# A change to a kernel

A Trainium2 kernel in Tile for eight cores. Each change is traced through the code before it is run; then its result is given, and at the end why.

## The inputs

From the reference program:

~~~python
D_MODEL = 2048
BATCH = 1
SEQ = 1024
DEPTH = 1
PLE_DIM = 256
D_MIX = D_MODEL
D_GLA = D_MIX // 2
D_SB = D_MIX - D_GLA
GLA_HEADS = 4
GLA_DK = (D_GLA // 2) // GLA_HEADS
GLA_DV = D_GLA // GLA_HEADS
GLA_GATE_RANK = 16
GLA_TAU = 16.0
GLA_CHUNK = 64
SB_HEADS = 8
SB_DH = D_SB // SB_HEADS
SB_BLOCK = 128
EPS = 1e-6
GLA_QK = GLA_HEADS * GLA_DK
SPLITS = [GLA_QK, GLA_QK, D_GLA, D_GLA, GLA_GATE_RANK, D_SB, D_SB, D_SB, D_SB]
D_IN = sum(SPLITS)
kernel_name = "hybrid_gla_stickbreaking_parallel_heads"
_drawn_inputs = setup_float32
def setup_float32(seed: int = 0) -> dict:
    key = jax.random.key(0)
    ks = jax.random.split(key, 12)
    f32 = jnp.float32
    x = jax.random.normal(ks[0], (BATCH, SEQ, D_MODEL), f32)
    p = jax.random.normal(ks[1], (DEPTH, BATCH, SEQ, PLE_DIM), f32)
    g_pre = 1.0 + 0.02 * jax.random.normal(ks[2], (DEPTH, D_MODEL), f32)
    w_in = jax.random.normal(ks[3], (DEPTH, D_MODEL, D_IN), f32) * D_MODEL ** -0.5
    w_a2 = jax.random.normal(ks[4], (DEPTH, GLA_GATE_RANK, GLA_QK), f32) * GLA_GATE_RANK ** -0.5
    b_a = 0.1 * jax.random.normal(ks[5], (DEPTH, GLA_QK), f32)
    g_gla_head = 1.0 + 0.02 * jax.random.normal(ks[6], (DEPTH, GLA_DV), f32)
    w_out = jax.random.normal(ks[7], (DEPTH, D_MIX, D_MODEL), f32) * D_MIX ** -0.5
    g_post = 1.0 + 0.02 * jax.random.normal(ks[8], (DEPTH, D_MODEL), f32)
    w_ple_gate = jax.random.normal(ks[9], (DEPTH, D_MODEL, D_MODEL), f32) * D_MODEL ** -0.5
    b_ple_gate = 0.02 * jax.random.normal(ks[10], (DEPTH, D_MODEL), f32)
    w_ple_proj = jax.random.normal(ks[11], (DEPTH, PLE_DIM, D_MODEL), f32) * PLE_DIM ** -0.5
    return {"x": x, "p": p, "g_pre": g_pre, "w_in": w_in, "w_a2": w_a2, "b_a": b_a,
            "g_gla_head": g_gla_head, "w_out": w_out, "g_post": g_post,
            "w_ple_gate": w_ple_gate, "b_ple_gate": b_ple_gate, "w_ple_proj": w_ple_proj}
def setup_float32(seed=0):
    import zlib
    import numpy as np
    out = dict(_drawn_inputs(seed))
    spreads = {}
    factors = {}
    for name, (base, spread) in spreads.items():
        noise = np.random.default_rng([zlib.crc32(name.encode()), seed]).standard_normal(out[name].shape)
        drawn = base * np.exp(spread * noise) if base else spread * noise
        out[name] = __import__('jax').numpy.asarray(drawn.astype(out[name].dtype))
    for name, factor in factors.items():
        out[name] = (out[name] * factor).astype(out[name].dtype)
    return out
def setup_inputs():
    return {k: jnp.asarray(v).astype(jnp.bfloat16) for k, v in setup_float32(0).items()}
~~~

## The kernel

This version passes the check below.

~~~python
import concourse.bass as bass
from concourse import mybir
from concourse.kernels.custom_comms.mesh import (
    tile_mesh_alltoall_device,
)
from concourse.libnrt import CoreAddress, get_dma_mask_from_physical, logical_to_physical_core_id
from contextlib import ExitStack
F32 = mybir.dt.float32
BF = mybir.dt.bfloat16
ACT = mybir.ActivationFunctionType
OP = mybir.AluOpType
GROUPS = [list(range(8))]
P = 128
EPS = 1e-6
KB = 1024
CL = 1e17
def input_shard_spec():
    return {
        "x": (None, ("core_a", "core_b", "hbm"), None),
        "p": (None, None, ("core_a", "core_b", "hbm"), None),
        "w_a2": (None, None, ("core_a", "core_b")),
        "b_a": (None, ("core_a", "core_b")),
        "g_gla_head": (None, "hbm"),
    }
def kernel(tc, ins, outs):
    with ExitStack() as es:
        build(tc, ins, outs, es)
def route(arm, dst):
    base = arm.logical - arm.logical % 8
    phys = logical_to_physical_core_id(base + dst, arm.node_id_4)
    to = CoreAddress.from_physical(phys)
    return to.pnc, to.rid, get_dma_mask_from_physical(arm.pa.phys % 128, phys % 128)
def route_in(arm, src, dst):
    base = arm.logical - arm.logical % 8
    a = logical_to_physical_core_id(base + src, arm.node_id_4)
    b = logical_to_physical_core_id(base + dst, arm.node_id_4)
    return get_dma_mask_from_physical(a % 128, b % 128)
class Filler:
    def __init__(self):
        self.q = []
    def add(self, g):
        self.q.append(g)
    def run(self, n):
        while n > 0 and self.q:
            try:
                next(self.q[0])
                n -= 1
            except StopIteration:
                self.q.pop(0)
    def drain(self):
        self.run(10 ** 9)
    def drain_first(self, k):
        left = len(self.q) - k
        while len(self.q) > max(left, 0):
            try:
                next(self.q[0])
            except StopIteration:
                self.q.pop(0)
def build(tc, ins, outs, es):
    nc = tc.nc
    x, p_in, w_in = ins["x"], ins["p"], ins["w_in"]
    out = outs[0]
    pid = nc.sync.partition_id()
    head = pid // 2
    const = es.enter_context(tc.tile_pool(name="const", bufs=1))
    big = es.enter_context(tc.tile_pool(name="big", bufs=1))
    att = es.enter_context(tc.tile_pool(name="att", bufs=1))
    work = es.enter_context(tc.tile_pool(name="work", bufs=2))
    mmp = es.enter_context(tc.tile_pool(name="mm", bufs=4, space=bass.MemoryType.PSUM))
    zzp = es.enter_context(tc.tile_pool(name="zz", bufs=2, space=bass.MemoryType.PSUM))
    trp = es.enter_context(tc.tile_pool(name="tr", bufs=1, space=bass.MemoryType.PSUM))
    pop = es.enter_context(tc.tile_pool(name="po", bufs=1, space=bass.MemoryType.PSUM))
    def mm(w=512, name="mm"):
        return mmp.tile([P, w], F32, name=name, tag="mm")
    wr = w_in[0].rearrange("(k p) c -> p k c", p=P)
    def wload(dst, off, k0=0, k1=16):
        nc.sync.dma_start(out=dst[:, k0:k1, :], in_=wr[:, k0:k1, bass.ds(off, dst.shape[-1])])
    wG = big.tile([P, 16, 128], BF, name="wG", offset=32 * KB)
    wsg = big.tile([P, 16, 128], BF, name="wsg", offset=36 * KB)
    wC = big.tile([P, 16, 128], BF, name="wC", offset=40 * KB)
    wqk = big.tile([P, 16, 256], BF, name="wqk", offset=44 * KB)
    wA = big.tile([P, 16, 128], BF, name="wA", offset=52 * KB)
    wB = big.tile([P, 16, 128], BF, name="wB", offset=56 * KB)
    xown = big.tile([P, 2048], BF, name="xown", offset=61 * KB)
    pieces = [(0, 2), (2, 2), (4, 4), (8, 4), (12, 4)]
    xs = [big.tile([P, nk, P], BF, name=f"xs{j}", offset=69 * KB + k0 * 256) for j, (k0, nk) in enumerate(pieces)]
    xq = [big.tile([P, 8, nk * P], BF, name=f"xq{j}", offset=2 * k0 * KB) for j, (k0, nk) in enumerate(pieces)]
    where = {k0 + i: (j, i) for j, (k0, nk) in enumerate(pieces) for i in range(nk)}
    nc.sync.dma_start(out=xown[:, 0:512], in_=x[0, :, 0:512])
    gprow = const.tile([16, P], BF, name="gprow")
    nc.scalar.dma_start(out=gprow[:], in_=ins["g_pre"][0].rearrange("(k p) -> k p", p=P))
    nc.scalar.dma_start(out=xown[:, 512:2048], in_=x[0, :, 512:2048])
    wlr = big.tile([P, 16, 16], BF, name="wlr", offset=115 * KB)
    wa2 = const.tile([16, P], BF, name="wa2")
    nc.scalar.dma_start(out=wa2[:], in_=ins["w_a2"][0])
    ba = const.tile([P, 1], BF, name="ba")
    nc.scalar.dma_start(out=ba[:], in_=ins["b_a"][0].rearrange("(p o) -> p o", o=1))
    def wpiece(k0, k1):
        wload(wG, head * P + (pid % 2) * 512, k0, k1)
        wload(wB, pid * P + 1024, k0, k1)
        wload(wA, pid * P + 5136, k0, k1)
    wpiece(0, 2)
    nc.sync.dma_start(out=wlr[:], in_=wr[:, :, 3072:3088])
    ident = const.tile([P, P], BF, name="ident")
    ones_pp = const.tile([P, P], BF, name="ones_pp")
    nc.gpsimd.memset(ones_pp[:], 1.0)
    zreg = nc.gpsimd.to_reg(0.0)
    nc.gpsimd.affine_select(ident[:], ones_pp[:], [[-1, P]], OP.is_equal, zreg, base=0, channel_multiplier=1)
    mhalf = const.tile([P, 4], F32, name="mhalf")
    nc.gpsimd.memset(mhalf[:], -0.5)
    onesf = big.tile([P, P], F32, name="onesf", offset=112 * KB)
    nc.gpsimd.memset(onesf[:], 1.0)
    pen0 = work.tile([P, P], BF, name="pen0", bufs=1)
    nc.gpsimd.memset(pen0[:], -1e30)
    pen = const.tile([P, P], BF, name="pen")
    nc.gpsimd.affine_select(pen[:], pen0[:], [[1, P]], OP.is_ge, zreg, base=0, channel_multiplier=-1)
    keep = const.tile([P, P], BF, name="keep")
    nc.gpsimd.affine_select(keep[:], ones_pp[:], [[1, P]], OP.is_ge, zreg, base=0, channel_multiplier=-1)
    zeros = const.tile([P, 1], BF, name="zeros")
    nc.gpsimd.memset(zeros[:], 0.0)
    cmask = const.tile([P, 4, P], BF, name="cmask")
    nc.gpsimd.memset(cmask[:], 1.0)
    nc.gpsimd.memset(cmask[:, :, 0:1], 0.0)
    S = att.tile([P, 8, P], BF, name="S")
    nc.gpsimd.memset(S[:], 0.0)
    vsb = att.tile([P, 8, P], BF, name="vsb")
    vg = att.tile([P, 8, P], BF, name="vg")
    gateg = att.tile([P, 8, P], BF, name="gateg")
    scale = float(128 ** -0.5)
    def pow_rstd(dst, ssq, n, width, name):
        r = work.tile([P, width], F32, name=name)
        nc.vector.tensor_scalar(r[:], ssq, 1.0 / n, EPS, OP.mult, OP.add)
        nc.gpsimd.tensor_tensor(dst, r[:], mhalf[:, 0:width], OP.pow)
    es.enter_context(tc.manual_schedule(engines={mybir.EngineType.PE, mybir.EngineType.SP}))
    warm = mm(512, "warm")
    def keep_warm(n):
        for _ in range(n):
            nc.tensor.matmul(warm[:].rearrange("p (r t) -> p r t", r=4), ones_pp[:], ones_pp[:].unsqueeze(1).broadcast_to([P, 4, P]), start=True, stop=True)
    keep_warm(3)
    gT = trp.tile([P, 16], BF, name="gTp", tag="tr")
    nc.tensor.transpose(gT[:], gprow[:], ident[0:16, 0:16])
    gpre = const.tile([P, 16], BF, name="gpre")
    sx = work.tile([P, 2], F32, name="sx")
    junk = big.tile([P, 2048], BF, name="junk", offset=117 * KB)
    rrs = big.tile([P, 129], F32, name="rrs", offset=113 * KB)
    rra = att.tile([P, 8, 129], F32, name="rra")
    lro = big.tile([16, P], BF, name="lro", offset=114 * KB)
    lrT = big.tile([16, 8, P], BF, name="lrT", offset=145 * KB)
    lrp = []
    cb = ExitStack()
    cc = cb.enter_context(tc.collective(replica_groups=GROUPS, shared_outs=[t[:] for t in xq] + [rra[:], lrT[:]], sems=7))
    mb = ExitStack()
    mb.enter_context(tc.manual_schedule(engines={mybir.EngineType.Activation, mybir.EngineType.DVE, mybir.EngineType.Pool}))
    gate_t = const.tile([1, 8], BF, name="gate_t")
    def x_send(j):
        cc.remote_dma_broadcast_einops(xq[j][:], xs[j][:].rearrange("p k t -> p (k t)"), remote_sem=cc.sems[j], repeat="R p f -> S p R f")
    for j, (k0, nk) in enumerate(pieces):
        tp = (zzp, zzp, trp, pop, zzp)[j].tile([P, nk, P], BF, name="tp", tag=("zz", "zz", "tr", "po", "zz")[j])
        for k in range(nk):
            nc.tensor.transpose(tp[:, k, :], xown[:, (k0 + k) * P:(k0 + k + 1) * P], ident[:])
        if j == 0:
            nc.vector.tensor_copy(gpre[:], gT[:])
        nc.vector.tensor_tensor(xs[j][:], tp[:], gpre[:, k0:k0 + nk].unsqueeze(2).broadcast_to([P, nk, P]), OP.mult)
        if j < 3:
            x_send(j)
        if j in (0, 2):
            nc.sync.dma_start(out=gate_t[0:1, 2 * j:2 * j + 2], in_=xs[j][0:1, 0, 0:2])
            wpiece(2 + j, 4 + 2 * j)
    nc.scalar.activation(junk[:, 0:512], xown[:, 0:512], ACT.Square, accum_out=sx[:, 0:1])
    nc.scalar.activation(junk[:, 512:2048], xown[:, 512:2048], ACT.Square, accum_out=sx[:, 1:2])
    sx1 = work.tile([P, 1], F32, name="sx1")
    nc.vector.reduce_sum(sx1[:], sx[:], axis=mybir.AxisListType.X)
    pow_rstd(rrs[:, 128:129], sx1[:], 2048, 1, "pre")
    for j in range(3):
        cc.wait_inc(cc.sems[j], 16, acquire=[xq[j][:]])
    def lr_mm(a, b):
        if not lrp:
            lrp.append(trp.tile([16, P], F32, name="lrp", tag="tr"))
        for k in range(a, b):
            j, kk = where[k]
            nc.tensor.matmul(lrp[0][:], wlr[:, k, :], xs[j][:, kk, :], start=(k == 0), stop=(k == 15))
    def row_scale():
        dg = big.tile([P, P], F32, name="dg", offset=116 * KB)
        nc.vector.tensor_scalar(dg[:], ident[:], rrs[:, 128:129], None, OP.mult)
        rr_ps = pop.tile([P, P], F32, name="rr", tag="po")
        nc.tensor.matmul(rr_ps[:], onesf[:], dg[:], start=True, stop=True)
        nc.vector.tensor_copy(rrs[:, 0:128], rr_ps[:])
        nc.vector.tensor_tensor(lro[:], lrp[0][:], rrs[0:16, 0:128], OP.mult)
        cc.remote_dma_broadcast_einops(rra[:], rrs[:], remote_sem=cc.sems[5], repeat="R p f -> S p R f")
        cc.remote_dma_broadcast_einops(lrT[:], lro[:], remote_sem=cc.sems[6], repeat="R p f -> S p R f")
        x_send(3)
        x_send(4)
        nc.sync.dma_start(out=gate_t[0:1, 6:8], in_=lro[0:1, 0:2])
        wpiece(8, 12)
        wpiece(12, 16)
        for j in range(3, 5):
            cc.wait_inc(cc.sems[j], 16, acquire=[xq[j][:]])
        cc.wait_inc(cc.sems[5], 16, acquire=[rra[:]])
        cc.wait_inc(cc.sems[6], 16, acquire=[lrT[:]])
    def xl(i, k):
        j, kk = where[k]
        return xq[j][:, i, kk * P:(kk + 1) * P]
    def xr(n, k):
        j, kk = where[k]
        return xq[j][:, 4 * n:4 * n + 4, kk * P:(kk + 1) * P]
    def projN(wt, i, width):
        ps = mm(width, "psN")
        for k in range(16):
            nc.tensor.matmul(ps[:], xl(i, k), wt[:, k, :], start=(k == 0), stop=(k == 15))
        return ps
    def genT(wt, c0, n, evac):
        ps = mm(512, "psT")
        for k in range(16):
            nc.tensor.matmul(ps[:].rearrange("p (r t) -> p r t", r=4), wt[:, k, c0:c0 + P], xr(n, k), start=(k == 0), stop=(k == 15))
            if k % 4 == 3 and k < 15:
                yield
        evac(ps, slice(n * 512, (n + 1) * 512))
        yield
    def allof(g):
        for _ in g:
            pass
    qT = big.tile([P, 1024], BF, name="qT", offset=147 * KB)
    kT = big.tile([P, 1024], BF, name="kT", offset=149 * KB)
    sgT = big.tile([P, 1024], BF, name="sgT", offset=137 * KB)
    mine = big.tile([P, 1024], BF, name="mine", offset=143 * KB)
    gqk = big.tile([P, 2, 1024], BF, name="gqk", offset=157 * KB)
    def ev_q(ps, sl):
        nc.scalar.copy(qT[:, sl], ps[:])
    def rows(sl):
        return rra[:, sl.start // P:sl.stop // P, 0:128]
    def t4(ap):
        return ap.rearrange("p (r t) -> p r t", r=4)
    def cols(h):
        return rra[:, 4 * h:4 * h + 4, 128:129].broadcast_to([P, 4, P])
    def ev_k(ps, sl):
        nc.vector.tensor_tensor(t4(kT[:, sl]), t4(ps[:]), rows(sl), OP.mult)
    def ev_sg(ps, sl):
        u = work.tile([P, 512], BF, name="usg", tag="h1")
        nc.vector.tensor_tensor(t4(u[:]), t4(ps[:]), rows(sl), OP.mult)
        sg = work.tile([P, 512], BF, name="sgs", tag="h2", bufs=1)
        nc.scalar.activation(sg[:], u[:], ACT.Sigmoid)
        nc.vector.tensor_tensor(sgT[:, sl], u[:], sg[:], OP.mult)
    ba32 = const.tile([P, 1], F32, name="ba32")
    nc.vector.tensor_copy(ba32[:], ba[:])
    IT = 1.0 / 16.0
    B = big.tile([P, 8, P], F32, name="B", offset=139 * KB)
    dec = att.tile([P, 8, 1], F32, name="dec")
    ei = att.tile([P, 8, P], BF, name="ei")
    e0 = att.tile([P, 8, P], BF, name="e0")
    eq = att.tile([P, 8, P], BF, name="eq")
    ek = [att.tile([P, 8, (s + 1) * 32], BF, name=f"ek{s}") for s in range(4)]
    def g2(w, name):
        return big.tile([P, 4, w], F32, name=name, tag="g2", bufs=10, offset=109 * KB)
    def decay_a(n):
        cs = slice(n * 4, (n + 1) * 4)
        pa = trp.tile([P, 512], F32, name="pa", tag="tr")
        nc.tensor.matmul(pa[:], wa2[:], lrT[:, cs, :].rearrange("p c t -> p (c t)"), start=True, stop=True)
        a1, a2 = g2(P, "a1"), g2(P, "a2")
        f1, f2 = (t[:].rearrange("p c t -> p (c t)") for t in (a1, a2))
        nc.scalar.activation(f2, pa[:], ACT.Abs, bias=ba32[:, 0:1])
        nc.vector.tensor_scalar(f1, pa[:], ba32[:, 0:1], 0.0, OP.add, OP.min)
        nc.scalar.activation(f2, f2, ACT.Exp, scale=-1.0)
        nc.scalar.activation(f2, f2, ACT.Ln, bias=1.0)
        nc.vector.tensor_tensor(f1, f1, f2, OP.subtract)
        nc.vector.tensor_tensor_scan(B[:, cs, :].rearrange("p c t -> p (c t)"), cmask[:].rearrange("p c t -> p (c t)"), f1, 0.0, OP.mult, OP.add)
    def decay_b(n):
        cs = slice(n * 4, (n + 1) * 4)
        Bn = B[:, cs, :]
        nc.scalar.activation(dec[:, cs, :], Bn[:, :, P - 1:P], ACT.Exp, scale=IT)
        nc.scalar.activation(ei[:, cs, :], Bn, ACT.Exp, scale=IT)
        d0 = g2(P, "d0")
        eng = nc.vector if n == 0 else nc.gpsimd
        eng.tensor_tensor(d0[:], Bn[:, :, P - 1:P].broadcast_to([P, 4, P]), Bn, OP.subtract)
        nc.scalar.activation(e0[:, cs, :], d0[:], ACT.Exp, scale=IT)
        dq = g2(P, "dq")
        for s in range(4):
            ref = Bn[:, :, s * 32 + 15:s * 32 + 16].broadcast_to([P, 4, 32])
            nc.vector.tensor_tensor(dq[:, :, s * 32:(s + 1) * 32], Bn[:, :, s * 32:(s + 1) * 32], ref, OP.subtract)
        nc.scalar.activation(eq[:, cs, :], dq[:], ACT.Exp, scale=IT)
        nc.vector.tensor_scalar(eq[:, cs, :], eq[:, cs, :], CL, None, OP.min)
        for s in range(4):
            wdt = (s + 1) * 32
            ref = Bn[:, :, s * 32 + 15:s * 32 + 16].broadcast_to([P, 4, wdt])
            dk = g2(wdt, "dk")
            eng.tensor_tensor(dk[:], ref, Bn[:, :, 0:wdt], OP.subtract)
            e = ek[s][:, cs, :]
            nc.scalar.activation(e, dk[:], ACT.Exp, scale=IT)
            nc.vector.tensor_scalar(e[:, :, s * 32:wdt], e[:, :, s * 32:wdt], CL, None, OP.min)
    pT = const.tile([P, 2, P], BF, name="pT")
    def p_trans():
        tp = trp.tile([P, 2, P], BF, name="tpp", tag="tr")
        for k in range(2):
            nc.tensor.transpose(tp[:, k, :], pin[:, k * P:(k + 1) * P], ident[:])
        nc.scalar.copy(pT[:], tp[:])
    nc.scalar.preload_act_table_set("natural_log_exp_and_others")
    rsp = const.tile([P, 8, 1], F32, name="rsp")
    rsn = const.tile([P, 8, 1], F32, name="rsn")
    psA = [mm(512, f"psA{h}") for h in range(2)]
    psG = [mm(512, f"psG{h}") for h in range(2)]
    psB = [zzp.tile([P, 512], F32, name="psB", tag="zz") for _ in range(2)]
    def stream(k):
        st, sp = k == 0, k == 15
        for n in range(2):
            nc.tensor.matmul(psG[n][:].rearrange("p (r t) -> p r t", r=4), wG[:, k, :], xr(n, k), start=st, stop=sp)
        for w_, ps in ((wB, psB), (wA, psA)):
            for i in range(8):
                nc.tensor.matmul(ps[i // 4][:, (i % 4) * P:(i % 4 + 1) * P], xl(i, k), w_[:, k, :], start=(st and i % 4 == 0), stop=sp, skip_group_check=True)
    lr_mm(0, 4)
    stream(0)
    lr_mm(4, 16)
    row_scale()
    mb.close()
    cb.close()
    wload(wqk[:, :, 0:128], pid * P + 3088)
    wload(wqk[:, :, 128:256], pid * P + 4112)
    wload(wsg, pid * P + 6160)
    wload(wC, pid * P + 2048)
    ghead = const.tile([P, P], BF, name="ghead")
    nc.sync.dma_start(out=ghead[:], in_=ins["g_gla_head"][0:1, :].broadcast_to([P, P]))
    pin = const.tile([P, 256], BF, name="pin")
    nc.sync.dma_start(out=pin[:], in_=p_in[0, 0])
    bple = const.tile([4, 512], BF, name="bple")
    nc.sync.dma_start(out=bple[:], in_=ins["b_ple_gate"][0].rearrange("(n c) -> n c", n=4))
    wple = big.tile([P, 2, 2048], BF, name="wple", offset=65 * KB)
    nc.sync.dma_start(out=wple[:], in_=ins["w_ple_proj"][0].rearrange("(k p) c -> p k c", p=P))
    wov = ins["w_out"][0].rearrange("(k p) c -> p k c", p=P)
    wos = [big.tile([P, 2048], BF, name=f"wos{k}", offset=(77 + 4 * k) * KB) for k in range(8)]
    for k in range(8):
        nc.sync.dma_start(out=wos[k][:], in_=wov[:, 8 + k, :])
    with tc.collective(replica_groups=GROUPS, shared_outs=[gqk[:]], sems=1, stream="gqk") as cc:
        for k in range(1, 16):
            stream(k)
            if k == 6:
                decay_a(0)
            if k == 8:
                decay_a(1)
                decay_b(0)
                decay_b(1)
                nc.vector.tensor_scalar(rsp[:], rra[:, :, 128:129], scale, None, OP.mult)
                nc.vector.tensor_scalar(rsn[:], rra[:, :, 128:129], -scale, None, OP.mult)
        for n in range(2):
            nc.vector.tensor_tensor(t4(mine[:, n * 512:(n + 1) * 512]), t4(psG[n][:]), rra[:, 4 * n:4 * n + 4, 0:128], OP.mult)
        for h in range(2):
            nc.vector.tensor_tensor(vsb[:, 4 * h:4 * h + 4, :], t4(psA[h][:]), cols(h), OP.mult)
        for h in range(2):
            nc.vector.tensor_tensor(vg[:, 4 * h:4 * h + 4, :], t4(psB[h][:]), cols(h), OP.mult)
        gq = genT(wqk, 0, 0, ev_q)
        next(gq)
        p_trans()
        for arm in tc.SwitchCoreId([mybir.EngineType.Pool], n=512):
            me = arm.logical % 8
            par = me % 2
            pnc, rid, mask = route(arm, me ^ 1)
            cc.remote_dma(gqk[:, par, :], mine[:], remote_sem=cc.sems[0], pid=pnc, routing_id=rid, dma_engine_mask=mask)
            nc.gpsimd.tensor_copy(gqk[:, par, :], mine[:])
            cc.wait_inc(cc.sems[0], bin(route_in(arm, me ^ 1, me)).count("1"), acquire=[gqk[:, 1 - par, :]])
    allof(gq)
    allof(genT(wqk, 128, 0, ev_k))
    def genC(h):
        ps = mm(512, "psC")
        p4 = ps[:].rearrange("p (i d) -> p i d", i=4)
        for i in range(4):
            for k in range(16):
                nc.tensor.matmul(p4[:, i, :], xl(4 * h + i, k), wC[:, k, :], start=(k == 0), stop=(k == 15))
            if i < 3:
                yield
        u = work.tile([P, 4, P], BF, name="uc", bufs=1)
        nc.vector.tensor_tensor(u[:], p4, cols(h), OP.mult)
        sg = work.tile([P, 4, P], BF, name="sgc", tag="h2", bufs=1)
        nc.scalar.activation(sg[:], u[:], ACT.Sigmoid)
        nc.vector.tensor_tensor(u[:], u[:], ghead[:].unsqueeze(1).broadcast_to([P, 4, P]), OP.mult)
        nc.vector.tensor_tensor(gateg[:, 4 * h:4 * h + 4, :], u[:], sg[:], OP.mult)
        yield
    pws = []
    def p_proj():
        pw = big.tile([P, 2048], BF, name="pw", offset=157 * KB)
        pws.append(pw)
        for n in range(4):
            ps = (trp, pop, zzp, zzp)[n].tile([P, 512], F32, name="pw_ps", tag=("tr", "po", "zz", "zz")[n])
            for k in range(2):
                nc.tensor.matmul(ps[:], pT[:, k, :], wple[:, k, n * 512:(n + 1) * 512], start=(k == 0), stop=(k == 1))
            nc.scalar.copy(pw[:, n * 512:(n + 1) * 512], ps[:])
    osb = big.tile([P, 8, P], BF, name="osb", offset=135 * KB)
    ws, kaps = {}, {}
    def sb_z(i):
        n = (i + 1) * P
        lq = qT[:, i * P:(i + 1) * P]
        kap = big.tile([P, 1024], F32, name="kap", tag="f4", bufs=2, offset=109 * KB)
        beta = big.tile([P, 1024], BF, name="beta", tag="b2", bufs=2, offset=117 * KB)
        for b in range(0, n, 512):
            e = min(n, b + 512)
            z = zzp.tile([P, 512], F32, name="z", tag="zz")
            last = e == n
            nc.tensor.matmul(z[:, 0:e - b], lq, kT[:, b:e], start=True, stop=not last, skip_group_check=True)
            if last:
                nc.tensor.matmul(z[:, n - P - b:n - b], ident[:], pen[:], start=False, stop=True, skip_group_check=True)
            nc.scalar.activation(kap[:, b:e], z[:, 0:e - b], ACT.Sigmoid, scale=rsn[:, i, :])
            nc.scalar.activation(beta[:, b:e], z[:, 0:e - b], ACT.Sigmoid, scale=rsp[:, i, :])
        R = big.tile([P, 1026], BF, name="R", tag="R", offset=125 * KB)
        nc.gpsimd.memset(R[:, n + 1:n + 2], 1.0)
        nc.vector.tensor_tensor_scan(R[:, 1:n + 1][:, ::-1], kap[:, 0:n][:, ::-1], zeros[:, 0:1].broadcast_to([P, n]), 1.0, OP.mult, OP.add)
        w = big.tile([P, 1024], BF, name="w", tag=f"w{i % 2}", offset=(128 if i % 2 else 155) * KB)
        nc.vector.tensor_tensor(w[:, 0:n], beta[:, 0:n], R[:, 2:n + 2], OP.mult)
        ws[i] = w
    wTs = {}
    def sb_t(i):
        w = ws.pop(i)
        tp = trp.tile([P, 8, P], BF, name="tpw", tag="tr")
        for j in range(i + 1):
            nc.tensor.transpose(tp[:, j, :], w[:, j * P:(j + 1) * P], ident[:])
        wT = big.tile([P, 8, P], BF, name="wT", tag="c2", bufs=2, offset=121 * KB)
        nc.scalar.copy(wT[:, 0:i + 1, :], tp[:, 0:i + 1, :])
        wTs[i] = wT
    def sb_pv(i):
        wT = wTs.pop(i)
        po = pop.tile([P, P], F32, name="po", tag="po")
        for j in range(i + 1):
            nc.tensor.matmul(po[:], vsb[:, j, :], wT[:, j, :], start=(j == 0), stop=(j == i))
        if i in (2, 3, 6, 7):
            nc.scalar.copy(osb[:, i, :], po[:])
        else:
            nc.vector.tensor_tensor(osb[:, i, :], po[:], sgT[:, i * P:(i + 1) * P], OP.mult)
    q3 = gqk[:, 0, :].rearrange("p (c t) -> p c t", c=8)
    k3 = gqk[:, 1, :].rearrange("p (c t) -> p c t", c=8)
    ksT = att.tile([P, 8, P], BF, name="ksT")
    stb = big.tile([P, 8, P], BF, name="stb", offset=132 * KB + 512)
    def gla_mults():
        nc.vector.tensor_tensor(e0[:], k3, e0[:], OP.mult)
        nc.vector.tensor_tensor(eq[:], q3, eq[:], OP.mult)
        for s in range(4):
            wdt = (s + 1) * 32
            nc.vector.tensor_tensor(ek[s][:], k3[:, :, 0:wdt], ek[s][:], OP.mult)
        nc.vector.tensor_tensor(ei[:], q3, ei[:], OP.mult)
    def gla_gen():
        tp = trp.tile([P, 8, P], BF, name="tpk", tag="tr")
        for c in range(8):
            nc.tensor.transpose(tp[:, c, :], e0[:, c, :], ident[:])
        nc.scalar.copy(ksT[:], tp[:])
        yield
        stp = None
        for c in range(7):
            if c % 4 == 0:
                pk = mm(512, "pk")
                for d in range(c, min(c + 4, 7)):
                    nc.tensor.matmul(pk[:, (d % 4) * P:(d % 4 + 1) * P], ksT[:, d, :], vg[:, d, :], start=True, stop=True)
            pkc = pk[:, (c % 4) * P:(c % 4 + 1) * P]
            stc = work.tile([P, P], F32, name="stc", bufs=3)
            if c == 0:
                nc.vector.tensor_copy(stc[:], pkc)
            else:
                nc.vector.scalar_tensor_tensor(stc[:], stp[:], dec[:, c, 0:1], pkc, OP.mult, OP.add)
            nc.gpsimd.tensor_copy(stb[:, c, :], stc[:])
            stp = stc
            if c == 3:
                yield
        yield
        for hh in range(2):
            S_ps = mm(512, "S_ps")[:].rearrange("p (c j) -> p c j", c=4)
            cs = slice(hh * 4, hh * 4 + 4)
            for s in range(4):
                wdt = (s + 1) * 32
                for c in range(4):
                    cc = hh * 4 + c
                    nc.tensor.matmul(S_ps[0:wdt, c, s * 32:wdt], ek[s][:, cc, :], eq[:, cc, s * 32:wdt], start=True, stop=True)
            for s in range(4):
                wdt = (s + 1) * 32
                if s:
                    nc.scalar.copy(S[0:s * 32, cs, s * 32:wdt], S_ps[0:s * 32, :, s * 32:wdt])
                nc.vector.tensor_tensor(S[s * 32:wdt, cs, s * 32:wdt], S_ps[s * 32:wdt, :, s * 32:wdt],
                                        keep[s * 32:wdt, s * 32:wdt].unsqueeze(1).broadcast_to([32, 4, 32]), OP.mult)
            yield
        yield from gla_out()
    og = big.tile([P, 8, 130], BF, name="og", offset=130 * KB)
    ssg = work.tile([P, 8, 1], F32, name="ssg", bufs=1)
    def gla_out():
        for hh in range(2):
            cs = slice(hh * 4, hh * 4 + 4)
            po = mm(512, "pog") if hh == 0 else pop.tile([P, 512], F32, name="pog1", tag="po")
            po = po[:].rearrange("p (c j) -> p c j", c=4)
            for c4 in range(4):
                c = hh * 4 + c4
                nc.tensor.matmul(po[:, c4, :], S[:, c, :], vg[:, c, :], start=True, stop=(c == 0))
                if c:
                    nc.tensor.matmul(po[:, c4, :], ei[:, c, :], stb[:, c - 1, :], start=False, stop=True)
            for c4 in range(4):
                c = hh * 4 + c4
                junk2 = work.tile([P, P], BF, name="junk2")
                if c4 < 3:
                    nc.scalar.activation(junk2[:], po[:, c4, :], ACT.Square, scale=scale, accum_out=ssg[:, c, :])
                else:
                    t = work.tile([P, P], BF, name="junk3", bufs=1)
                    nc.vector.tensor_scalar(t[:], po[:, c4, :], scale, None, OP.mult)
                    nc.vector.scalar_tensor_tensor(junk2[:], t[:], 1.0, t[:], OP.mult, OP.mult, accum_out=ssg[:, c, :])
            nc.vector.scalar_tensor_tensor(og[:, cs, 0:128], po, scale, gateg[:, cs, :], OP.mult, OP.mult)
            nc.vector.tensor_copy(og[:, cs, 128:129], ssg[:, cs, :])
            nc.vector.tensor_tensor(og[:, cs, 129:130], ssg[:, cs, :], og[:, cs, 128:129], OP.subtract)
            yield
    rsb = att.tile([P, 8, P], BF, name="rsb")
    rg = att.tile([P, 8, 130], BF, name="rg")
    wog = [None] * 8
    gof = [44, 48, 52, 56, 73, 151, 147, 32]
    def load_wog(*ks):
        for k in ks:
            wog[k] = big.tile([P, 2048], BF, name=f"wog{k}", offset=gof[k] * KB)
            nc.sync.dma_start(out=wog[k][:], in_=wov[:, k, :])
    wgv = ins["w_ple_gate"][0].rearrange("(k p) c -> p k c", p=P)
    wgs = [None] * 16
    def load_wg(k, off):
        wgs[k] = big.tile([P, 2048], BF, name=f"wg{k}", offset=off)
        nc.sync.dma_start(out=wgs[k][:], in_=wgv[:, k, :])
    load_wog(4, 5, 2, 3, 7)
    load_wg(0, 139 * KB)
    load_wg(1, 143 * KB)
    gla_mults()
    F = Filler()
    F.add(genT(wqk, 0, 1, ev_q))
    F.add(genT(wqk, 128, 1, ev_k))
    for n in range(2):
        F.add(genT(wsg, 0, n, ev_sg))
    for h in range(2):
        F.add(genC(h))
    G = gla_gen()
    plan = ("z3 f2 g z2 f2 t3 f2 g v3 t2 f2 k v2 z7 f2 g z6 f2 t7 f1 z5 f1 g v7 t6 f1 z4 f1 v6 t5 f1 m g v5 t4 f1 z1 f1 v4 z0 t1 f1 v1 g t0 f1 v0")
    for ev in plan.split():
        op, n = ev[0], int(ev[1:] or 0)
        if op == "z":
            sb_z(n)
            if n == 0:
                load_wog(6)
        elif op == "t":
            sb_t(n)
        elif op == "v":
            sb_pv(n)
        elif op == "f":
            F.run(n)
        elif op == "g":
            next(G, None)
        elif op == "k":
            load_wog(0, 1)
        elif op == "m":
            load_wg(2, 36 * KB)
            for c in (2, 6):
                of = osb[:, c:c + 2, :].rearrange("p c t -> p (c t)")
                nc.vector.tensor_tensor(of, of, sgT[:, c * P:(c + 2) * P], OP.mult)
    tile_mesh_alltoall_device(tc, rsb[:], osb[:], replica_groups=GROUPS)
    gpost = big.tile([P, 2048], BF, name="gpost", offset=135 * KB)
    nc.sync.dma_start(out=gpost[:], in_=ins["g_post"][0:1, :].broadcast_to([P, 2048]))
    F.drain()
    load_wg(3, 40 * KB)
    for _ in G:
        pass
    tile_mesh_alltoall_device(tc, rg[:], og[:], replica_groups=GROUPS)
    load_wg(4, 130 * KB + 512)
    for k in range(8):
        load_wg(5 + k, 4 * k * KB)
    for k in range(3):
        load_wg(13 + k, (109 + 4 * k) * KB)
    gTt = att.tile([P, 8, P], BF, name="gTt")
    mix = [mm(512, f"mix{n}") for n in range(4)]
    def mixS(k):
        for n in range(4):
            nc.tensor.matmul(mix[n][:], rsb[:, k, :], wos[k][:, n * 512:(n + 1) * 512], start=(k == 0), stop=False)
    for k in range(7):
        mixS(k)
    sq = work.tile([P, 4], F32, name="sq4")
    nc.vector.reduce_sum(sq[:], rg[:, :, 128:130].rearrange("p (h two) o -> p h two o", two=2), axis=mybir.AxisListType.XY)
    rh = work.tile([P, 4], F32, name="rh")
    pow_rstd(rh[:], sq[:], 256, 4, "hd")
    diag = work.tile([P, 4, P], BF, name="diag", bufs=1)
    for h in range(4):
        nc.vector.tensor_scalar(diag[:, h, :], ident[:], rh[:, h:h + 1], None, OP.mult)
    for h in range(2):
        tg = zzp.tile([P, 4, P], F32, name="tg", tag="zz")
        for k in range(4):
            kk = h * 4 + k
            nc.tensor.matmul(tg[:, k, :], rg[:, kk, 0:128], diag[:, kk // 2, :], start=True, stop=True)
        if h == 0:
            nc.vector.tensor_copy(gTt[:, 0:4, :], tg[:])
        else:
            nc.scalar.copy(gTt[:, 4:8, :], tg[:])
    mixS(7)
    s4 = work.tile([P, 4], F32, name="s4")
    tms = []
    for n in range(4):
        sl = slice(n * 512, (n + 1) * 512)
        for k in range(8):
            nc.tensor.matmul(mix[n][:], gTt[:, k, :], wog[k][:, sl], start=False, stop=(k == 7))
        jk = work.tile([P, 512], BF, name="jk", tag="h2", bufs=1)
        nc.scalar.activation(jk[:], mix[n][:], ACT.Square, accum_out=s4[:, n:n + 1])
        tm = big.tile([P, 512], F32, name=f"tm{n}", offset=(113 + 8 + 2 * n) * KB)
        nc.vector.tensor_tensor(tm[:], mix[n][:], gpost[:, sl], OP.mult)
        tms.append(tm)
    p_proj()
    s1 = work.tile([P, 1], F32, name="s1")
    nc.vector.reduce_sum(s1[:], s4[:], axis=mybir.AxisListType.X)
    rp = work.tile([P, 1], F32, name="rp")
    pow_rstd(rp[:], s1[:], 2048, 1, "post")
    h_sb = big.tile([P, 2048], BF, name="h_sb", offset=44 * KB)
    hT = big.tile([P, 16, P], BF, name="hT", offset=48 * KB)
    every = big.tile([P, 8, 2048], BF, name="every", offset=77 * KB)
    y = every[:, 0, :]
    spans = [(0, 512), (512, 512), (1024, 448), (1472, 320), (1792, 256)]
    ga = [mm(w, f"ga{n}") for n, (c0, w) in enumerate(spans) if n < 4]
    def gate_bias(n):
        c0, w = spans[n]
        c = c0
        while c < c0 + w:
            e = min(c0 + w, (c // 512 + 1) * 512)
            b = c // 512
            nc.tensor.matmul(ga[n][:, c - c0:e - c0], ident[0:4, b:b + 1].broadcast_to([4, P]), bple[:, c - b * 512:e - b * 512],
                             start=(c == c0), stop=False, skip_group_check=True)
            c = e
    def gate_mm(n, k):
        c0, w = spans[n]
        nc.tensor.matmul(ga[n][:], hT[:, k, :], wgs[k][:, c0:c0 + w], start=False, stop=(k == 15), skip_group_check=True)
    def gate_out(n):
        c0, w = spans[n]
        sl = slice(c0, c0 + w)
        sgm = work.tile([P, w], BF, name="sgm", tag="h1")
        nc.scalar.activation(sgm[:], ga[n][:], ACT.Sigmoid)
        t2 = work.tile([P, w], BF, name="t2", tag="t2")
        nc.vector.tensor_tensor(t2[:], sgm[:], pws[0][:, sl], OP.mult)
        nc.vector.tensor_tensor(y[:, sl], t2[:], h_sb[:, sl], OP.add)
    def h_chunk(n):
        sl = slice(n * 512, (n + 1) * 512)
        nc.vector.scalar_tensor_tensor(h_sb[:, sl], tms[n][:], rp[:, 0:1], xown[:, sl], OP.mult, OP.add)
        tp = zzp.tile([P, 4, P], BF, name="tph", tag="zz")
        for k in range(4):
            nc.tensor.transpose(tp[:, k, :], h_sb[:, n * 512 + k * P:n * 512 + (k + 1) * P], ident[:])
        nc.scalar.copy(hT[:, n * 4:(n + 1) * 4, :], tp[:])
    ov = out[0].rearrange("(r p) f -> p r f", p=P)
    with tc.collective(replica_groups=GROUPS, shared_outs=[every[:, 1:8, :]], sems=5) as cc:
        for n in range(4):
            gate_bias(n)
        h_chunk(0)
        h_chunk(1)
        for k in range(4):
            gate_mm(0, k)
        h_chunk(2)
        for k in range(4, 8):
            gate_mm(0, k)
        h_chunk(3)
        for k in range(8, 16):
            gate_mm(0, k)
        gate_out(0)
        for n in range(1, 5):
            if n == 4:
                ga.append(zzp.tile([P, spans[4][1]], F32, name="ga4", tag="zz"))
                gate_bias(4)
            for k in range(16):
                gate_mm(n, k)
            gate_out(n)
        for arm in tc.SwitchCoreId([mybir.EngineType.Pool, mybir.EngineType.SP], n=512):
            me = arm.logical % 8
            if not me:
                cc.wait_entry_barrier(synchronizes=[every[:, 1:8, :]])
            got = sum(bin(route_in(arm, r, 0)).count("1") for r in range(1, 8))
            for n, (c0, w) in enumerate(spans):
                sl = slice(c0, c0 + w)
                if me:
                    pnc, rid, mask = route(arm, 0)
                    cc.remote_dma(every[:, me, sl], y[:, sl], remote_sem=cc.sems[n], pid=pnc, routing_id=rid, dma_engine_mask=mask)
                else:
                    cc.wait_inc(cc.sems[n], got, acquire=[every[:, 1:8, sl]])
                    nc.sync.dma_start(out=ov[:, :, sl], in_=every[:, :, sl])
~~~

## The check

Each version is built for the chip and then run in the instruction-level simulator with its race detector on. The run must end, and the outputs must be finite and agree with the reference within bounds. A version can fail by a data race, a semaphore race, a deadlock, NaN or inf, wrong values, a read of memory that it has not written, or a refusal by the build. The simulator fills memory that was never written with NaN and refuses most reads of bytes that still belong to an earlier tile. Tile gives a tile its slot at its first write; tiles of one tag take their slots in the order in which the code first writes them, while other ready work may be reordered; a deadlock over slots is found when the kernel is built. The race detector takes semaphore waits and drains, with what follows from them, as order. Queue order serves between TensorE's matmuls and transposes, except in the row-tile case below; on another engine it does not order a compute instruction's write after an earlier compute instruction's read, whatever the distance. It also counts as data races, when nothing orders them, two engines on one PSUM bank and 32-partition quadrant, reads included; two matmuls from different row tiles of one tiling mode into one bank and quadrant; and two Pool instructions in which different Q7 cores both read or both write the same 16 partitions, the cores being counted from each operand's start partition. A wait on an engine's compute instruction covers its earlier compute instructions. Most reads of SBUF or PSUM bytes last written under another tensor's name are refused, padding included.

## Change 1, to the kernel above

~~~diff
--- before.py
+++ after.py
@@ -80,27 +80,24 @@
     wC = big.tile([P, 16, 128], BF, name="wC", offset=40 * KB)
     wqk = big.tile([P, 16, 256], BF, name="wqk", offset=44 * KB)
     wA = big.tile([P, 16, 128], BF, name="wA", offset=52 * KB)
-    wB = big.tile([P, 16, 128], BF, name="wB", offset=56 * KB)
+    wB = big.tile([P, 16, 144], BF, name="wB", offset=56 * KB)
     xown = big.tile([P, 2048], BF, name="xown", offset=61 * KB)
     pieces = [(0, 2), (2, 2), (4, 4), (8, 4), (12, 4)]
     xs = [big.tile([P, nk, P], BF, name=f"xs{j}", offset=69 * KB + k0 * 256) for j, (k0, nk) in enumerate(pieces)]
     xq = [big.tile([P, 8, nk * P], BF, name=f"xq{j}", offset=2 * k0 * KB) for j, (k0, nk) in enumerate(pieces)]
     where = {k0 + i: (j, i) for j, (k0, nk) in enumerate(pieces) for i in range(nk)}
     nc.sync.dma_start(out=xown[:, 0:512], in_=x[0, :, 0:512])
+    nc.sync.dma_start(out=xown[:, 512:2048], in_=x[0, :, 512:2048])
     gprow = const.tile([16, P], BF, name="gprow")
     nc.scalar.dma_start(out=gprow[:], in_=ins["g_pre"][0].rearrange("(k p) -> k p", p=P))
-    nc.scalar.dma_start(out=xown[:, 512:2048], in_=x[0, :, 512:2048])
-    wlr = big.tile([P, 16, 16], BF, name="wlr", offset=115 * KB)
-    wa2 = const.tile([16, P], BF, name="wa2")
-    nc.scalar.dma_start(out=wa2[:], in_=ins["w_a2"][0])
-    ba = const.tile([P, 1], BF, name="ba")
-    nc.scalar.dma_start(out=ba[:], in_=ins["b_a"][0].rearrange("(p o) -> p o", o=1))
     def wpiece(k0, k1):
         wload(wG, head * P + (pid % 2) * 512, k0, k1)
-        wload(wB, pid * P + 1024, k0, k1)
+        wload(wB[:, :, 0:128], pid * P + 1024, k0, k1)
+        nc.sync.dma_start(out=wB[:, k0:k1, 128:144], in_=wr[:, k0:k1, 3072:3088])
         wload(wA, pid * P + 5136, k0, k1)
     wpiece(0, 2)
-    nc.sync.dma_start(out=wlr[:], in_=wr[:, :, 3072:3088])
+    wa2 = const.tile([16, P], BF, name="wa2")
+    ba = const.tile([P, 1], BF, name="ba")
     ident = const.tile([P, P], BF, name="ident")
     ones_pp = const.tile([P, P], BF, name="ones_pp")
     nc.gpsimd.memset(ones_pp[:], 1.0)
@@ -144,11 +141,10 @@
     junk = big.tile([P, 2048], BF, name="junk", offset=117 * KB)
     rrs = big.tile([P, 129], F32, name="rrs", offset=113 * KB)
     rra = att.tile([P, 8, 129], F32, name="rra")
-    lro = big.tile([16, P], BF, name="lro", offset=114 * KB)
-    lrT = big.tile([16, 8, P], BF, name="lrT", offset=145 * KB)
-    lrp = []
+    lrT = big.tile([16, 1024], BF, name="lrT", offset=145 * KB)
+    lr = att.tile([P, 8, 16], BF, name="lr")
     cb = ExitStack()
-    cc = cb.enter_context(tc.collective(replica_groups=GROUPS, shared_outs=[t[:] for t in xq] + [rra[:], lrT[:]], sems=7))
+    cc = cb.enter_context(tc.collective(replica_groups=GROUPS, shared_outs=[t[:] for t in xq] + [rra[:]], sems=6))
     mb = ExitStack()
     mb.enter_context(tc.manual_schedule(engines={mybir.EngineType.Activation, mybir.EngineType.DVE, mybir.EngineType.Pool}))
     gate_t = const.tile([1, 8], BF, name="gate_t")
@@ -161,42 +157,37 @@
         if j == 0:
             nc.vector.tensor_copy(gpre[:], gT[:])
         nc.vector.tensor_tensor(xs[j][:], tp[:], gpre[:, k0:k0 + nk].unsqueeze(2).broadcast_to([P, nk, P]), OP.mult)
-        if j < 3:
+        if j < 4:
             x_send(j)
-        if j in (0, 2):
-            nc.sync.dma_start(out=gate_t[0:1, 2 * j:2 * j + 2], in_=xs[j][0:1, 0, 0:2])
-            wpiece(2 + j, 4 + 2 * j)
+        if j == 1:
+            nc.sync.dma_start(out=gate_t[0:1, 0:2], in_=xs[1][0:1, 0, 0:2])
+            wpiece(2, 4)
+            nc.sync.dma_start(out=wa2[:], in_=ins["w_a2"][0])
+            nc.sync.dma_start(out=ba[:], in_=ins["b_a"][0].rearrange("(p o) -> p o", o=1))
+        if j == 3:
+            nc.sync.dma_start(out=gate_t[0:1, 2:4], in_=xs[3][0:1, 0, 0:2])
+            wpiece(4, 8)
+            wpiece(8, 12)
+    keep_warm(8)
     nc.scalar.activation(junk[:, 0:512], xown[:, 0:512], ACT.Square, accum_out=sx[:, 0:1])
     nc.scalar.activation(junk[:, 512:2048], xown[:, 512:2048], ACT.Square, accum_out=sx[:, 1:2])
     sx1 = work.tile([P, 1], F32, name="sx1")
     nc.vector.reduce_sum(sx1[:], sx[:], axis=mybir.AxisListType.X)
     pow_rstd(rrs[:, 128:129], sx1[:], 2048, 1, "pre")
+    dg = big.tile([P, P], F32, name="dg", offset=116 * KB)
+    nc.vector.tensor_scalar(dg[:], ident[:], rrs[:, 128:129], None, OP.mult)
     for j in range(3):
         cc.wait_inc(cc.sems[j], 16, acquire=[xq[j][:]])
-    def lr_mm(a, b):
-        if not lrp:
-            lrp.append(trp.tile([16, P], F32, name="lrp", tag="tr"))
-        for k in range(a, b):
-            j, kk = where[k]
-            nc.tensor.matmul(lrp[0][:], wlr[:, k, :], xs[j][:, kk, :], start=(k == 0), stop=(k == 15))
+    x_send(4)
+    wpiece(12, 16)
     def row_scale():
-        dg = big.tile([P, P], F32, name="dg", offset=116 * KB)
-        nc.vector.tensor_scalar(dg[:], ident[:], rrs[:, 128:129], None, OP.mult)
-        rr_ps = pop.tile([P, P], F32, name="rr", tag="po")
+        rr_ps = trp.tile([P, P], F32, name="rr", tag="tr")
         nc.tensor.matmul(rr_ps[:], onesf[:], dg[:], start=True, stop=True)
         nc.vector.tensor_copy(rrs[:, 0:128], rr_ps[:])
-        nc.vector.tensor_tensor(lro[:], lrp[0][:], rrs[0:16, 0:128], OP.mult)
         cc.remote_dma_broadcast_einops(rra[:], rrs[:], remote_sem=cc.sems[5], repeat="R p f -> S p R f")
-        cc.remote_dma_broadcast_einops(lrT[:], lro[:], remote_sem=cc.sems[6], repeat="R p f -> S p R f")
-        x_send(3)
-        x_send(4)
-        nc.sync.dma_start(out=gate_t[0:1, 6:8], in_=lro[0:1, 0:2])
-        wpiece(8, 12)
-        wpiece(12, 16)
         for j in range(3, 5):
             cc.wait_inc(cc.sems[j], 16, acquire=[xq[j][:]])
         cc.wait_inc(cc.sems[5], 16, acquire=[rra[:]])
-        cc.wait_inc(cc.sems[6], 16, acquire=[lrT[:]])
     def xl(i, k):
         j, kk = where[k]
         return xq[j][:, i, kk * P:(kk + 1) * P]
@@ -251,10 +242,20 @@
     ek = [att.tile([P, 8, (s + 1) * 32], BF, name=f"ek{s}") for s in range(4)]
     def g2(w, name):
         return big.tile([P, 4, w], F32, name=name, tag="g2", bufs=10, offset=109 * KB)
+    def decay_tl(n):
+        tl = (trp if n == 0 else zzp).tile([16, 512], BF, name="tl", tag=("tr", "zz")[n])
+        sl = slice(n * 512, (n + 1) * 512)
+        for i in range(4):
+            nc.tensor.transpose(tl[:, i * P:(i + 1) * P], lr[:, n * 4 + i, :], ident[:])
+        if n == 0:
+            nc.vector.tensor_copy(lrT[:, sl], tl[:])
+        else:
+            nc.scalar.copy(lrT[:, sl], tl[:])
     def decay_a(n):
+        sl = slice(n * 512, (n + 1) * 512)
         cs = slice(n * 4, (n + 1) * 4)
-        pa = trp.tile([P, 512], F32, name="pa", tag="tr")
-        nc.tensor.matmul(pa[:], wa2[:], lrT[:, cs, :].rearrange("p c t -> p (c t)"), start=True, stop=True)
+        pa = mm(512, "pa")
+        nc.tensor.matmul(pa[:], wa2[:], lrT[:, sl], start=True, stop=True)
         a1, a2 = g2(P, "a1"), g2(P, "a2")
         f1, f2 = (t[:].rearrange("p c t -> p (c t)") for t in (a1, a2))
         nc.scalar.activation(f2, pa[:], ACT.Abs, bias=ba32[:, 0:1])
@@ -297,28 +298,29 @@
     rsn = const.tile([P, 8, 1], F32, name="rsn")
     psA = [mm(512, f"psA{h}") for h in range(2)]
     psG = [mm(512, f"psG{h}") for h in range(2)]
-    psB = [zzp.tile([P, 512], F32, name="psB", tag="zz") for _ in range(2)]
+    psB = [zzp.tile([P, 3, 144], F32, name="psB", tag="zz") for _ in range(2)] + [pop.tile([P, 3, 144], F32, name="psB2", tag="po")]
     def stream(k):
         st, sp = k == 0, k == 15
         for n in range(2):
             nc.tensor.matmul(psG[n][:].rearrange("p (r t) -> p r t", r=4), wG[:, k, :], xr(n, k), start=st, stop=sp)
-        for w_, ps in ((wB, psB), (wA, psA)):
-            for i in range(8):
-                nc.tensor.matmul(ps[i // 4][:, (i % 4) * P:(i % 4 + 1) * P], xl(i, k), w_[:, k, :], start=(st and i % 4 == 0), stop=sp, skip_group_check=True)
-    lr_mm(0, 4)
+        for i in range(8):
+            nc.tensor.matmul(psB[i // 3][:, i % 3, :], xl(i, k), wB[:, k, :], start=(st and i % 3 == 0), stop=sp, skip_group_check=True)
+        for i in range(8):
+            nc.tensor.matmul(psA[i // 4][:, (i % 4) * P:(i % 4 + 1) * P], xl(i, k), wA[:, k, :], start=(st and i % 4 == 0), stop=sp, skip_group_check=True)
     stream(0)
-    lr_mm(4, 16)
+    stream(1)
+    stream(2)
     row_scale()
     mb.close()
     cb.close()
+    pin = const.tile([P, 256], BF, name="pin")
+    nc.sync.dma_start(out=pin[:], in_=p_in[0, 0])
     wload(wqk[:, :, 0:128], pid * P + 3088)
     wload(wqk[:, :, 128:256], pid * P + 4112)
     wload(wsg, pid * P + 6160)
     wload(wC, pid * P + 2048)
     ghead = const.tile([P, P], BF, name="ghead")
     nc.sync.dma_start(out=ghead[:], in_=ins["g_gla_head"][0:1, :].broadcast_to([P, P]))
-    pin = const.tile([P, 256], BF, name="pin")
-    nc.sync.dma_start(out=pin[:], in_=p_in[0, 0])
     bple = const.tile([4, 512], BF, name="bple")
     nc.sync.dma_start(out=bple[:], in_=ins["b_ple_gate"][0].rearrange("(n c) -> n c", n=4))
     wple = big.tile([P, 2, 2048], BF, name="wple", offset=65 * KB)
@@ -328,25 +330,30 @@
     for k in range(8):
         nc.sync.dma_start(out=wos[k][:], in_=wov[:, 8 + k, :])
     with tc.collective(replica_groups=GROUPS, shared_outs=[gqk[:]], sems=1, stream="gqk") as cc:
-        for k in range(1, 16):
+        for k in range(3, 16):
             stream(k)
-            if k == 6:
-                decay_a(0)
-            if k == 8:
-                decay_a(1)
-                decay_b(0)
-                decay_b(1)
-                nc.vector.tensor_scalar(rsp[:], rra[:, :, 128:129], scale, None, OP.mult)
-                nc.vector.tensor_scalar(rsn[:], rra[:, :, 128:129], -scale, None, OP.mult)
+        for b in range(3):
+            c = min(3, 8 - 3 * b)
+            nc.vector.tensor_tensor(lr[:, 3 * b:3 * b + c, :], psB[b][:, 0:c, 128:144], rra[:, 3 * b:3 * b + c, 128:129].broadcast_to([P, c, 16]), OP.mult)
         for n in range(2):
             nc.vector.tensor_tensor(t4(mine[:, n * 512:(n + 1) * 512]), t4(psG[n][:]), rra[:, 4 * n:4 * n + 4, 0:128], OP.mult)
+        for b in range(3):
+            for c in range(min(3, 8 - 3 * b)):
+                nc.scalar.mul(vg[:, 3 * b + c, :], psB[b][:, c, 0:128], rra[:, 3 * b + c, 128:129])
+        gq = genT(wqk, 0, 0, ev_q)
+        next(gq)
+        decay_tl(0)
+        decay_tl(1)
+        next(gq)
+        decay_a(0)
+        decay_a(1)
+        p_trans()
+        decay_b(0)
+        decay_b(1)
         for h in range(2):
             nc.vector.tensor_tensor(vsb[:, 4 * h:4 * h + 4, :], t4(psA[h][:]), cols(h), OP.mult)
-        for h in range(2):
-            nc.vector.tensor_tensor(vg[:, 4 * h:4 * h + 4, :], t4(psB[h][:]), cols(h), OP.mult)
-        gq = genT(wqk, 0, 0, ev_q)
-        next(gq)
-        p_trans()
+        nc.vector.tensor_scalar(rsp[:], rra[:, :, 128:129], scale, None, OP.mult)
+        nc.vector.tensor_scalar(rsn[:], rra[:, :, 128:129], -scale, None, OP.mult)
         for arm in tc.SwitchCoreId([mybir.EngineType.Pool], n=512):
             me = arm.logical % 8
             par = me % 2
@@ -356,6 +363,8 @@
             cc.wait_inc(cc.sems[0], bin(route_in(arm, me ^ 1, me)).count("1"), acquire=[gqk[:, 1 - par, :]])
     allof(gq)
     allof(genT(wqk, 128, 0, ev_k))
+    allof(genT(wqk, 0, 1, ev_q))
+    allof(genT(wqk, 128, 1, ev_k))
     def genC(h):
         ps = mm(512, "psC")
         p4 = ps[:].rearrange("p (i d) -> p i d", i=4)
@@ -416,7 +425,7 @@
         po = pop.tile([P, P], F32, name="po", tag="po")
         for j in range(i + 1):
             nc.tensor.matmul(po[:], vsb[:, j, :], wT[:, j, :], start=(j == 0), stop=(j == i))
-        if i in (2, 3, 6, 7):
+        if i >= 6:
             nc.scalar.copy(osb[:, i, :], po[:])
         else:
             nc.vector.tensor_tensor(osb[:, i, :], po[:], sgT[:, i * P:(i + 1) * P], OP.mult)
@@ -511,16 +520,15 @@
     load_wog(4, 5, 2, 3, 7)
     load_wg(0, 139 * KB)
     load_wg(1, 143 * KB)
+    load_wog(0, 1)
     gla_mults()
     F = Filler()
-    F.add(genT(wqk, 0, 1, ev_q))
-    F.add(genT(wqk, 128, 1, ev_k))
     for n in range(2):
         F.add(genT(wsg, 0, n, ev_sg))
     for h in range(2):
         F.add(genC(h))
     G = gla_gen()
-    plan = ("z3 f2 g z2 f2 t3 f2 g v3 t2 f2 k v2 z7 f2 g z6 f2 t7 f1 z5 f1 g v7 t6 f1 z4 f1 v6 t5 f1 m g v5 t4 f1 z1 f1 v4 z0 t1 f1 v1 g t0 f1 v0")
+    plan = ("z7 f2 z6 f2 t7 f1 z5 f1 v7 t6 f1 g z4 f1 v6 t5 f1 g z3 v5 m t4 f1 g z2 f1 v4 t3 g z1 f1 v3 g t2 z0 f1 v2 t1 g v1 t0 f1 v0")
     for ev in plan.split():
         op, n = ev[0], int(ev[1:] or 0)
         if op == "z":
@@ -539,7 +547,7 @@
             load_wog(0, 1)
         elif op == "m":
             load_wg(2, 36 * KB)
-            for c in (2, 6):
+            for c in (6,):
                 of = osb[:, c:c + 2, :].rearrange("p c t -> p (c t)")
                 nc.vector.tensor_tensor(of, of, sgT[:, c * P:(c + 2) * P], OP.mult)
     tile_mesh_alltoall_device(tc, rsb[:], osb[:], replica_groups=GROUPS)
~~~

### Trace

1. The hunks, in order:
   - `wB` grows to [P,16,144] at 56 KB. `wlr` goes, and its 16 columns load into `wB[:, :, 128:144]`. The second `xown` half, `wa2` and `ba` move to SP.
   - `lro` and the shared `lrT` go. A plain `lrT` [16,1024] at 145 KB and `lr` in `att` appear; sems go from 7 to 6.
   - `x_send(3)` moves into the loop and `x_send(4)` follows the first waits. Gate DMAs and `wpiece` calls move, and `keep_warm(8)` is added.
   - `dg` leaves `row_scale`. `rr` moves to tag "tr". The `lr_mm` matmuls, two broadcasts and the wait on sems[6] go.
   - `decay_tl` is new. `pa` moves to tag "mm".
   - `psB` becomes two zz tiles and one po tile of [P,3,144]. Three streams run before `row_scale`.
   - `pin` loads earlier. The decay block moves after the stream, and `vg` goes to ScalarE.
   - The second q and k halves run early. `osb` copying changes to `i >= 6`, `load_wog(0, 1)` moves, the plan is rewritten, and "m" covers only c=6.

2. SBUF ranges. `wB` takes 16*144*2 = 4608 B, so 56 KB to 60.5 KB; `xown` starts at 61 KB. `lrT` takes 145 to 147 KB, between `mine` (143 to 145) and `qT` (147). Total, in 32 B steps: `big` reaches 161 KB = 164864. `att` is ten 2048 B tiles, 4128, 32, 5120, 2080 and the new 256 = 32096. `const` is about 5120 and `work` about 10400. The sum is 212480, against 208 KiB = 212992. It fits with 512 B spare, on the approximate limit that the Trainium skill gives.

3. `psB` accumulation. A tile is 432 fp32 = 1728 B, within one bank. At k=0, i=0, 3 and 6 have start; i=1 writes columns 144 to 287 without it. The Trainium skill's PSUM page says `first_mm` clears the bits of the whole bank and a later matmul overwrites where the bit is clear. So i=1, 2, 4, 5 and 7 overwrite first and add from k=1. Tile 2 uses only its columns 0 and 1, and the reads take `0:c` with c=2. No unwritten third block is read.

4. Weights for the early streams. `stream(0)` and `stream(1)` read k=0,1 from `wpiece(0, 2)`, which now includes the 16 columns. `stream(2)` reads piece (2,4), loaded at j=1 behind the gate on `xs[1]`. `wpiece(4, 8)`, `(8, 12)` and `(12, 16)` cover the rest. Every column of `wB` is written before its read.

5. Does the new exchange order hang? Pool order is sends 0 to 3, `pow`, waits 0 to 2, send 4, the `rra` broadcast, waits 3, 4, 5. Each core sends 0 to 2 before waiting. `rra` needs `rr`, which TensorE issues after `stream(2)`. That reads only `xq[0]` (k=0,1) and `xq[1]` (k=2), acquired by the earlier waits. DVE does `dg` after `pow`, whose Pool predecessors need from DVE only xs[0..3], already ahead on DVE. There is no cycle. The sem indices are 0 to 5, so 6 suffice, and each has its own transfer.

6. SP in manual order: the gates wait for `xs[1]` and `xs[3]`, which need `xown`, queued earlier. `ba` is loaded before `ba32` reads it, and that copy waits on nothing TensorE does later. This closes.

7. PSUM tags at the start.
   - zz: tp0, tp1, tp4, then psB0, psB1.
   - po: tp3, then psB2.
   - tr: gTp, tp2, rr, tl0, tpp.
   - mm: warm, psG0, psG1, psA0; psA1 takes the slot of `warm`, whose last matmuls precede the stream.

   All evacuations precede the next writer's need.

8. After the stream: psT takes a slot that the `mine` product frees, pa0 the other. Could pa1 block, psA being read only by the later `vsb` products? pa0 is read by Abs and the add/min, which need nothing from pa1; the `vsb` products need only `psA` and `rra`, on a DVE that is no longer manual. Either slot comes free. tl1 in zz waits for psB0, whose readers are the `lr` product and the ScalarE `mul` calls; neither waits for tl1. No cycle.

9. Operands. `lr` reads one PSUM input and SBUF `rra` broadcast to [P,c,16]; b=2 covers 6:8. `nc.scalar.mul` takes a [P,1] fp32 scalar, which ACTIVATE accepts as a pointer scale. `lr` and `vg` read the same bank from two engines, but on one tile, which the framework serialises. `decay_tl` transposes bf16 [P,16] into bf16 [16,128], unit step and even count, so each element lands in place.

10. Values. `lr[:, c, :]` is x·w for core c's tokens times `rra[:, c, 128]`, the token's rstd; the transposes give column c*128+t, as the old `lrT` had. `vg` uses the same scale with 3b+c from 0 to 7. Matches.

11. Does the plan read `gateg` or `sgT` too early? Filler steps: each `genT` takes 4, each `genC` 4. Steps before "v5" and "m": 2+2+1+1+1+1+1 = 9, so both `wsg` generators (8) are finished. That also lets "m" load `wg2` at 36 KB over `wsg`. The sixth "g" runs `gla_out` for hh=0 and needs `genC(0)`, complete at step 12; 13 steps precede it. The seventh runs after `F.drain()`.

12. `osb` rows 0 to 5 are multiplied in `sb_pv`, and 6, 7 are copied and multiplied at "m", after v7 and v6. Every row once.

13. `w` tags hold one slot per parity: z5 follows t7, z4 t6, z3 t5, z2 t4, z1 t3, z0 t2. `load_wog(6)` over q and k follows z0, the last z. `load_wog(0, 1)` over `wqk` follows all four genT calls. All ordered.

14. Weighing: no fault was found. The riskiest new access is the pa1/tl1 slot reuse while `psA` and `psB` are live, closed by `nc.scalar.activation(f2, pa[:], ACT.Abs, ...)` with the add/min for pa0 and by the `nc.scalar.mul(vg...)` reads. The narrow SBUF margin is a residual risk. The forecast is a pass.

Verdict before the run: it passes the check (chance of passing: 82 in 100).

### Result

The version passed the check.

## Why change 1 passed

A near version read memory that it had not written, or went out of bounds:

~~~text
concourse.bass_interp.WorkerFailure: Worker process crashed during simulation: 1 (exit code 1), 3 (exit code 1), 4 (exit code 1), 6 (exit code 1), 7 (exit code 1), 8 (exit code 1)
Worker 1 raised RuntimeError: Attempt to read data for sbuf tensor ba_146 (id: 25) accessed memory that's uninitialized
(The other workers' errors are in this exception's `raised`, and on stderr.)
~~~

From that version to this one:

~~~diff
--- before.py
+++ after.py
@@ -163,4 +163,6 @@
             nc.sync.dma_start(out=gate_t[0:1, 0:2], in_=xs[1][0:1, 0, 0:2])
             wpiece(2, 4)
+            nc.sync.dma_start(out=wa2[:], in_=ins["w_a2"][0])
+            nc.sync.dma_start(out=ba[:], in_=ins["b_a"][0].rearrange("(p o) -> p o", o=1))
         if j == 3:
             nc.sync.dma_start(out=gate_t[0:1, 2:4], in_=xs[3][0:1, 0, 0:2])
@@ -312,6 +314,4 @@
     mb.close()
     cb.close()
-    nc.sync.dma_start(out=wa2[:], in_=ins["w_a2"][0])
-    nc.sync.dma_start(out=ba[:], in_=ins["b_a"][0].rearrange("(p o) -> p o", o=1))
     pin = const.tile([P, 256], BF, name="pin")
     nc.sync.dma_start(out=pin[:], in_=p_in[0, 0])
~~~

The easiest place to break was the moved `ba` load. `nc.vector.tensor_copy(ba32[:], ba[:])` stands in the code after the input loop but before `stream(0)`, `row_scale()` and `mb.close()`. In this version the load of `ba` stands inside `if j == 1:`, behind a gate on `xs[1]`, so it is written ahead of the copy in code order and Tile makes the copy wait for it.

The near version issued the same `ba` and `wa2` loads after `mb.close()` and `cb.close()`. A dependency is drawn from a write only to reads that come later in the code, so there the copy had no writer to wait for. The message names `ba_146` as "uninitialized", which fits this copy, the only read of `ba`; the two hunks are the only lines that differ. `wa2` was safe in either place: its first read is in `decay_a`, after both positions.

The gate brings no cycle: `xs[1]` needs DVE, `xown` and the transposes, none of which waits for `ba`. The rule comes from the section "The check" (a version fails by a read of memory that it has not written) and the message; the ordering by code position is how Tile tracks accesses.

On a chip. No chip run of this version is shown, and a pass in the simulator leaves that open.

The trace in hindsight. Step 6 decided it: "`ba` is loaded before `ba32` reads it". It gave the line no more than a clause, and the final step ranked slot reuse of `pa1` and `tl1` as riskiest, not this.

Step 5 is false in "Pool order is sends 0 to 3, `pow`, waits 0 to 2, send 4", which counts the waits as Pool work: `cc.wait_inc` executes nothing and holds no engine by default. "Each core sends 0 to 2 before waiting" holds only as the order of the code; the first instruction that waits for a count is a TensorE read in `stream(0)`. Later accesses of the `acquire=` buffers wait, and `x_send(4)` reads `xs[4]` and writes `xq[4]`, none of the buffers that waits 0 to 2 acquire, so `x_send(4)` is not behind those counts. The conclusion of no cycle stands.

Step 1 miscounts in "two broadcasts and the wait on sems[6] go": only the broadcast of `lrT` is removed, while `x_send(3)` and `x_send(4)` leave `row_scale` and are issued earlier. Nothing later rests on that count.

The run settles the open doubt over the 212480 B sum and the one over the slots.

To carry over. When a change moves the load of a small constant, find its first read in code order, including a copy such as `ba32` that stands well before the main use, and check that the load is issued above it.
